# A change to a kernel

A Trainium2 kernel in Tile. Each change is traced through the code before it is run; then its result is given, and at the end why.

## The inputs

From the reference program:

~~~python
D_MODEL = 1024
BATCH = 1
SEQ = 1024
DEPTH = 2
N_MIXERS = 2
N_RET = (DEPTH + 1) // 2
N_S5 = DEPTH // 2
RET_HEADS = 4
RET_DK = D_MODEL // RET_HEADS
RET_DV = 2 * RET_DK
RET_QK = RET_HEADS * RET_DK
RET_V = RET_HEADS * RET_DV
RET_PROJ = 2 * RET_QK + 2 * RET_V
RET_CHUNK = 128
ROPE_BASE = 10000.0
S5_GROUP = 16
S5_GROUPS = D_MODEL // S5_GROUP
S5_STATE = 64
DT_MIN = 1e-3
DT_MAX = 1e-1
D_FF = 2816
CONV_W = 3
EPS = 1e-6
kernel_name = "hybrid_retention_s5_convffn_adaln"
~~~

The reference program's inputs, by name, type and shape:

~~~text
x: float32 [1, 1024, 1024]
c: float32 [1, 1024]
pos: int32 [1, 1024]
ada_w: float32 [2, 1024, 6144]
ada_b: float32 [2, 6144]
ret_w_in: float32 [1, 1024, 6144]
ret_w_out: float32 [1, 2048, 1024]
s5_w_in: float32 [1, 1024, 1024]
s5_lam_re: float32 [1, 64, 64]
s5_lam_im: float32 [1, 64, 64]
s5_log_dt: float32 [1, 64]
s5_b_re: float32 [1, 64, 64, 16]
s5_b_im: float32 [1, 64, 64, 16]
s5_c_re: float32 [1, 64, 16, 64]
s5_c_im: float32 [1, 64, 16, 64]
s5_d: float32 [1, 1024]
s5_w_glu: float32 [1, 1024, 2048]
ffn_w_up: float32 [2, 1024, 5632]
ffn_conv_w: float32 [2, 3, 1, 2816]
ffn_conv_b: float32 [2, 2816]
ffn_w_down: float32 [2, 2816, 1024]
final_norm_g: float32 [1024]
~~~

## The kernel

This version passes the check below. Parts that the changes do not touch are left out, as marked.

~~~python
import math
from contextlib import ExitStack
from functools import partial
import numpy as np
import concourse.bass as bass
import concourse.tile as tile
from concourse import mybir
from concourse._compat import with_exitstack
F32 = mybir.dt.float32
F32R = mybir.dt.float32r
I32 = mybir.dt.int32
AF = mybir.ActivationFunctionType
ALU = mybir.AluOpType
PSUM = bass.MemoryType.PSUM
P = 128
T = 1024
D = 1024
KT = D // P
HW = 512
# ... lines 20 to 25 left out
FF = 2816
NFF = FF // P
# ... lines 28 to 39 left out
C_ID = 0
# ... lines 41 to 70 left out
def trunk_kernel(ctx: ExitStack, tc: tile.TileContext, x, c, pos, ada_w, ada_b, ret_w_in, ret_w_out,
# ... lines 72 to 75 left out
    NS = 33
    slots_p = ctx.enter_context(tc.tile_pool(name="slots", bufs=1))
    w_p = ctx.enter_context(tc.tile_pool(name="w", bufs=5))
    a_p = ctx.enter_context(tc.tile_pool(name="ada", bufs=1))
    t_p = ctx.enter_context(tc.tile_pool(name="tmp", bufs=1))
    k_p = ctx.enter_context(tc.tile_pool(name="const", bufs=1))
    s_p = ctx.enter_context(tc.tile_pool(name="small", bufs=3))
    ps_p = ctx.enter_context(tc.tile_pool(name="ps", bufs=1, space=PSUM))
    V = nc.vector
    A = nc.scalar
    PE = nc.tensor
    GP = nc.gpsimd
    SP = nc.sync
    free = list(range(NS))
    where = {}
    def take(dt=F32, name="s", newest=False):
        i = free.pop(-1 if newest else 0)
        t = slots_p.tile([P, T], dt, tag=f"s{i}", name=name)
        where[id(t)] = (i, t)
        return t
    def drop(*ts):
        for t in ts:
            free.append(where.pop(id(t))[0])
    def bank(i, name="bk"):
        return ps_p.tile([P, HW], F32, tag=f"b{i}", name=name)
    class Rot:
        def __init__(self, ids):
            self.ids, self.i = ids, 0
# ... lines 104 to 107 left out
    def gp_tt(out, in0, in1, op):
        GP.tensor_tensor(out=out, in0=in0, in1=in1, op=op)
    def gp_ts(out, in0, c_):
        GP.tensor_scalar(out=out, in0=in0, scalar1=c_, scalar2=1.0, op0=ALU.mult, op1=ALU.mult)
    def hsl(h):
        return slice(h * HW, (h + 1) * HW)
    def f(ap):
        return ap.bitcast(F32)
    def cols8(w, c0):
        return w[:, c0:c0 + P].rearrange("(k p) n -> p k n", p=P)
    def weight_list():
        w = ret_w_in[0]
        for h in range(HEADS):
            for j in range(4):
                yield ("g", h, j), cols8(w, 4096 + h * DV + j * P), 8
            for j in range(2):
                yield ("q", h, j), cols8(w, h * DK + j * P), 8
            for j in range(2):
                yield ("k", h, j), cols8(w, 1024 + h * DK + j * P), 8
            for a in range(2):
                for kk in range(2):
                    c0 = 2048 + h * DV + a * 256
                    yield ("v", h, a, kk), w[kk * 512:(kk + 1) * 512, c0:c0 + 256].rearrange("(k p) n -> p k n", p=P), 4
        w = ret_w_out[0]
        for b in range(HEADS):
            for mp in range(4):
                yield ("ro", b, mp), w[b * DV:(b + 1) * DV, mp * 256:(mp + 1) * 256].rearrange("(k p) n -> p k n", p=P), 4
        yield from ffn_list(0)
        for j in range(8):
            yield ("si", j), cols8(s5_w_in[0], j * P), 8
        for m in range(8):
# ... lines 139 to 203 stand in the diff
    def bg(n=1):
        while n and bgq:
            try:
                next(bgq[0])
                n -= 1
            except StopIteration:
                bgq.pop(0)
    def tick(n=1):
        W.pump()
        bg(n)
    def bg_drain():
        while bgq:
            bg(1)
    cst = k_p.tile([P, C_END], F32, name="cst")
    A.dma_start(out=cst[:, 0:P], in_=const[:, 0:P])
    ident = cst[:, C_ID:C_ID + P]
# ... lines 220 to 224 left out
    A.activation(out=warm, in_=ones, func=AF.Silu)
    xnat = [take(F32, f"xnat{t}") for t in range(8)]
    def x_load(t):
        SP.dma_start(out=xnat[t], in_=x[0, t * P:(t + 1) * P, :])
    x_load(0)
    rows1 = t_p.tile([104, P], F32, tag="tB", name="rows1")
    A.dma_start(out=rows1[0:8], in_=c.rearrange("b (k p) -> (b k) p", p=P))
    A.dma_start(out=rows1[8:104], in_=ada_b.rearrange("l (m p) -> (l m) p", p=P))
    lam = t_p.tile([G, 4, SS], F32, tag="tE", name="lam")
    ldt = k_p.tile([G, 3], F32, name="ldt")
    A.dma_start(out=lam[:, 0, :], in_=lam_re[0])
    A.dma_start(out=lam[:, 1, :], in_=lam_im[0])
    A.dma_start(out=ldt[:, 0:1], in_=log_dt.rearrange("o g -> g o"))
# ... lines 238 to 244 left out
        A.activation(out=cond, in_=bk[:, 0:8], func=AF.Silu)
# ... lines 246 to 263 left out
        V.transpose(out=raw, in_=acc)
        V.reduce_sum(out=asum[:, l * 6 + m - 2, :], in_=raw.rearrange("p (c j) -> p c j", j=32), axis=mybir.AxisListType.X)
    def ada_fin(bk):
# ... lines 267 to 269 left out
        A.activation(out=one, in_=bk[0:32, 0:n], func=AF.Copy)
        yield
        yield
        raw = a_p.tile([P, D], F32, tag="ar", name="ar", bufs=2)
# ... lines 274 to 280 left out
        V.tensor_tensor(out=mods[:, 2:12, :], in0=raw[:, 0:80].rearrange("p (i k) -> p i k", k=8),
                        in1=adab[:, 16:96].rearrange("p (i k) -> p i k", k=8), op=ALU.add)
        V.tensor_scalar(out=mods[:, 4:11:3, :], in0=mods[:, 4:11:3, :], scalar1=1.0, scalar2=None, op0=ALU.add)
    def mod(l, m, kt):
        return mods[:, l * 6 + m, kt:kt + 1]
    def ada_bg(order, nb):
# ... lines 287 to 290 left out
                raws[i] = a_p.tile([P, D], F32, tag="ar", name="ar", bufs=2)
# ... lines 292 to 295 left out
        for i, (l, m, kt) in enumerate(seq):
            load(i + 1)
            if kt == 0:
                acc = a_p.tile([P, D], F32, tag="aacc", name="aacc")
            raw = raws.pop(i)
            ada_acc(GP, acc, raw, kt, kt == 0)
            yield
            if kt == 7:
                ada_fold(acc, raw, l, m)
        yield
        yield from ada_fin(nb())
    x_d = tc.dram_tile((8, P, T), F32, name="x_d")
    act_d = tc.dram_tile((HEADS * 4, P, T), F32, name="act_d")
    def plain(t, h):
        return t[:, hsl(h)]
    def chalf(t, h):
        return t.rearrange("p (t c) -> p t c", t=8)[:, :, h * 64:(h + 1) * 64]
    def chalf_n(t, h):
        return t.rearrange("p (t c) -> p c t", t=8)[:, h * 64:(h + 1) * 64, :]
    def as_sel(ap, sel):
        if sel is chalf:
            return ap.rearrange("p (t c) -> p t c", t=8)
# ... lines 318 to 323 stand in the diff
            self.acc = a_p.tile([P, 2, HW], F32, tag="aacc", name="nacc")
            self.sq = a_p.tile([P, 2, HW], F32, tag="ar", name="ar", bufs=2)
            self.n = 0
            self.xn = None
            self.run = []
        def add(self, h, m, xt, last=False):
            xv = self.sel(xt, h)
            acc = self.acc[:, h, :]
            if m == 0:
                A.activation(out=as_sel(acc, self.sel), in_=xv, func=AF.Square)
            else:
                sq = self.sq[:, self.n % 2, :]
                self.n += 1
                A.activation(out=as_sel(sq, self.sel), in_=xv, func=AF.Square)
                if last:
                    V.tensor_tensor(out=acc, in0=acc, in1=sq, op=ALU.add)
                else:
                    gp_tt(acc, acc, sq, ALU.add)
        def rstd(self, h, bk):
            for i in range(4):
                PE.matmul(bk[:, i:i + 1], lhsT=self.acc[:, h, i * P:(i + 1) * P], rhs=ones, start=True, stop=True)
            ve = s_p.tile([P, 4], F32, tag="ve", name="ve")
            V.tensor_scalar(out=ve, in0=bk[:, 0:4], scalar1=1.0 / D, scalar2=EPS, op0=ALU.mult, op1=ALU.add)
            rs = s_p.tile([P, 4], F32, tag="rs", name="rs")
            GP.tensor_tensor(out=rs, in0=ve, in1=mhalf, op=ALU.pow)
            return rs
        def steps(self, h, xs, l, ms, dst, bk_s, bk_r):
            rs = self.rstd(h, bank(bk_s))
            yield True
            br = bank(bk_r)
# ... lines 354 to 356 left out
            rb = as_sel(br, self.sel)
            if self.xn is None:
                t0 = a_p.tile([P, 2, HW], F32, tag="ar", name="ar", bufs=2)
# ... lines 360 to 362 left out
            for k in range(9):
                if k < 8:
# ... lines 365 to 368 left out
                    if k % 2:
                        V.scalar_tensor_tensor(out=xn, in0=xv, scalar=mod(l, ms + 1, k), in1=rb, op0=ALU.mult, op1=ALU.mult)
                        A.activation(out=self.sel(dst[k][0], h), in_=xn, func=AF.Identity, bias=mod(l, ms, k))
                    else:
                        V.tensor_tensor(out=xn, in0=xv, in1=rb, op=ALU.mult)
                        A.activation(out=xn, in_=xn, func=AF.Identity, scale=mod(l, ms + 1, k), bias=mod(l, ms, k))
                if k:
                    j = k - 1
                    xn = as_sel(self.xn[j % 4], self.sel)
                    hi, lo = self.sel(dst[j][0], h), self.sel(dst[j][1], h)
                    if j % 2:
                        V.scalar_tensor_tensor(out=lo, in0=xn, scalar=mod(l, ms, j), in1=f(hi), op0=ALU.add, op1=ALU.subtract)
                    else:
                        V.tensor_copy(hi, xn)
                        gp_tt(lo, xn, f(hi), ALU.subtract)
# ... lines 384 to 391 stand in the diff
                    if next(self.run[0]):
                        return
                    n -= 1
                except StopIteration:
                    self.run.pop(0)
        def flush(self):
            while self.run:
                self.step()
        def behind(self, m):
            if m and m != 2:
                self.step(2 if m in (5, 7) else 1)
        def lead(self, k):
            if k % 2 == 0:
# ... lines 405 to 414 stand in the diff
        o = as_sel(bk, sel)
        for k in ks:
            ah, al = sel(act[k][0], h), sel(act[k][1], h)
            mm3(o, wh[:, k, cols], wl[:, k, cols], ah, al, part[0] and k == ks[0], part[1] and k == ks[-1])
            if mid is not None and k == MID:
                mid()
    def gemm_group(bks, ws, act, h, sel, step):
        for kp in range(0, KT, 2):
            for bk, (wh, wl) in zip(bks, ws):
                for k in (kp, kp + 1):
                    mm3(as_sel(bk, sel), wh[:, k, :], wl[:, k, :], sel(act[k][0], h), sel(act[k][1], h), k == 0, k == 7)
            step(kp)
            step(kp + 1)
    def wrap_angle(ang, k, E, p=None):
        E.tensor_scalar(out=k, in0=ang, scalar1=INV_2PI, scalar2=MAGIC, op0=ALU.mult, op1=ALU.add)
        E.tensor_scalar(out=k, in0=k, scalar1=-MAGIC, scalar2=1.0, op0=ALU.add, op1=ALU.mult)
# ... lines 431 to 437 left out
        V.tensor_scalar(out=ang, in0=ang, scalar1=-PI_LO, scalar2=PI_LO, op0=ALU.max, op1=ALU.min)
# ... lines 439 to 443 left out
        A.activation(out=sin, in_=ang, func=AF.Sin, scale=sgn)
        V.scalar_tensor_tensor(out=k, in0=ang, scalar=-1.0, in1=ang, op0=ALU.mult, op1=ALU.max)
        A.activation(out=cos, in_=k, func=AF.Sin, scale=-1.0, bias=hpi)
# ... lines 447 to 452 left out
    def blk_load(b):
        ts = [take(F32, "blk") for _ in range(4)]
# ... lines 455 to 459 left out
    def blk_acc(b, between=None):
        ts = ada_blk.pop(b)
        if b % 2:
            acc = a_p.tile([P, 2, HW], F32, tag="ar", name="ar", bufs=2)
        else:
            acc = a_p.tile([P, 2, HW], F32, tag="aacc", name="bacc")
        ngp = 0 if b == 0 else 0
        part, tot = acc[:, 0, :], acc[:, 1, :]
        for kt in range(8):
            raw = ts[kt // 2][:, (kt % 2) * HW:(kt % 2 + 1) * HW]
# ... lines 470 to 494 left out
    junk = t_p.tile([P, T], F32, tag="tA", name="junk")
# ... lines 496 to 500 left out
        rs = s_p.tile([P, 4], F32, tag="rs", name="rs")
        bks = [bank(k) for k in range(8)]
# ... lines 503 to 516 left out
        V.tensor_scalar(out=ve, in0=ssq[:, h * 4:h * 4 + 4], scalar1=1.0 / D, scalar2=EPS, op0=ALU.mult, op1=ALU.add)
        GP.tensor_tensor(out=rs, in0=ve, in1=mhalf, op=ALU.pow)
# ... lines 519 to 523 left out
        br = bank(0)
# ... lines 525 to 531 left out
    A.activation(out=rbs[:, HW:T], in_=br, func=AF.Copy)
# ... lines 533 to 535 left out
    hT = []
# ... lines 537 to 565 left out
        cs = slice(i * 16, (i + 1) * 16)
        GP.tensor_tensor(out=lam[:, 2, cs], in0=ldt[:, 1:2].to_broadcast([G, 16]), in1=lam[:, 2, cs], op=ALU.pow)
    def blk_mm(b, j):
        wh, wl = ws[j]
# ... lines 570 to 583 left out
    ws = [W.get(("g", 0, j), more=(j > 0)) for j in range(3)]
    SP.dma_start(out=cst[:, P:C_END], in_=const[:, P:C_END])
    SP.dma_start(out=posi, in_=pos.to_broadcast([P, T]))
# ... lines 587 to 608 left out
            kang = t_p.tile([P, T], F32, tag="tB", name="kang")
# ... lines 610 to 614 left out
        A.dma_start(out=x_d[k], in_=xT[k])
# ... lines 616 to 624 left out
        rows2 = t_p.tile([96, P], F32, tag="tC", name="rows2")
        SP.dma_start(out=rows2[0:66], in_=ffn_conv_w[0].rearrange("k o (t p) -> (k o t) p", p=P))
        SP.dma_start(out=rows2[66:88], in_=ffn_conv_b[0:1].rearrange("l (t p) -> (l t) p", p=P))
        SP.dma_start(out=rows2[88:96], in_=final_g.rearrange("(k p) -> k p", p=P))
        rows3 = t_p.tile([88, P], F32, tag="tD", name="rows3")
        SP.dma_start(out=rows3[0:66], in_=ffn_conv_w[1].rearrange("k o (t p) -> (k o t) p", p=P))
        SP.dma_start(out=rows3[66:88], in_=ffn_conv_b[1:2].rearrange("l (t p) -> (l t) p", p=P))
        yield
        b1 = bank(6)
# ... lines 634 to 644 left out
        for hf in range(2):
# ... lines 646 to 655 left out
        for hf in range(2):
# ... lines 657 to 664 left out
                tmp = t_p.tile([P, 2, HW], F32, tag="tA", name="rtmp")
# ... lines 666 to 673 left out
        bk = GB()
# ... lines 675 to 683 left out
        A.activation(out=vt[:, 0:512], in_=bk, func=AF.Copy)
        V.tensor_tensor(out=vt[:, 512:1024], in0=bk, in1=f(vt[:, 0:512]), op=ALU.subtract)
# ... lines 686 to 696 left out
            H.pp = t_p.tile([P, 2, 2, P], F32R, tag="tD", name="pp")
            H.kk = t_p.tile([P, 2, 2, 256], F32R, tag="tB", name="kk")
            H.qq = t_p.tile([P, 2, 2, 2, P], F32R, tag="tC", name="qq")
        pf = H.pf[:, r, :]
        V.tensor_tensor(out=pf, in0=st[:, 0:P], in1=cst[:, C_MASK + H.h * P:C_MASK + (H.h + 1) * P], op=ALU.mult)
        ph, pl = H.pp[:, r, 0, :], H.pp[:, r, 1, :]
        V.tensor_copy(ph, pf)
        V.tensor_tensor(out=pl, in0=pf, in1=f(ph), op=ALU.subtract)
        H.P[ci] = (ph, pl)
# ... lines 706 to 732 left out
            H.on = t_p.tile([P, 2, HW], F32, tag="tA", name="on")
# ... lines 734 to 738 left out
        V.tensor_tensor(out=ve, in0=mv[:, 1:2], in1=cst[:, C_EPS + H.h:C_EPS + H.h + 1], op=ALU.add)
        rs = s_p.tile([P, 1], F32, tag="grs", name="grs")
        GP.tensor_tensor(out=rs, in0=ve, in1=mhalf[:, 0:1], op=ALU.pow)
# ... lines 742 to 760 left out
        ci, ob, mv, rs = H.n
        r = ci % 2
        nb = s_p.tile([P, 1], F32, tag="gnb", name="gnb")
        V.scalar_tensor_tensor(out=nb, in0=mv[:, 0:1], scalar=-1.0, in1=rs, op0=ALU.mult, op1=ALU.mult)
        A.activation(out=H.on[:, r, :], in_=ob, func=AF.Identity, scale=rs, bias=nb)
# ... lines 766 to 772 left out
        V.tensor_tensor(out=sg, in0=sg, in1=tb.rearrange("p (v t) -> p v t", v=4), op=ALU.mult)
# ... lines 774 to 803 left out
    def tt(o, a, b, op):
        V.tensor_tensor(out=o, in0=a, in1=b, op=op)
# ... lines 806 to 872 left out
        def put(o, w, src):
            SP.dma_start(out=s5p_d[:, :, o:o + w].rearrange("j p w -> p j w"), in_=src)
# ... lines 875 to 1052 left out
    RA = Rot([2, 3, 4, 5, 0, 1])
# ... lines 1054 to 1070 left out
    for h in range(HEADS):
# ... lines 1072 to 1090 left out
        for ci in range(NCH):
# ... lines 1092 to 1094 left out
            if late is not None:
                s3(H, late)
                late = None
# ... lines 1098 to 1125 left out
            if h == HEADS - 1 and ci == NCH - 3:
                late = ci
# ... lines 1128 to 1135 left out
    bgq.append(load_act(1, nxt))
    for mp in (2, 3):
        ro_unit(act, 0, mp)
    for b in range(1, HEADS):
        bg_drain()
        for a_, b_ in act:
            drop(a_, b_)
        act = nxt
        if b + 1 < HEADS:
            nxt = []
            bgq.append(load_act(b + 1, nxt))
            for mp in range(4):
                ro_unit(act, b, mp)
# ... lines 1149 to 1239 stand in the diff
            for i, ff in enumerate(ffs):
                wh, wl = ws[i]
# ... lines 1242 to 1265 stand in the diff
            bks = {m: DB() for m in ms}
            for i, ff in enumerate(ffs):
                wh, wl = ws[i]
                for m in ms:
                    mm3(bks[m], wh[:, 0, m * P:(m + 1) * P], wl[:, 0, m * P:(m + 1) * P],
                        acts[ff][0][:, hsl(hf)], acts[ff][1][:, hsl(hf)], i == 0, i == 3)
                if i < 1:
                    nrm.step(1)
                if i:
                    W.done()
                    W.pump()
                if i == 3:
                    nrm.step(2)
            W.done()
            return bks
        def down_part(m, c0, nc):
            bk = DB()
            sel = lambda t: t[:, hsl(c0 // 64)].rearrange("p (t c) -> p t c", t=8)[:, :, c0 % 64:c0 % 64 + nc]
            o = bk[:, 0:8 * nc].rearrange("p (t c) -> p t c", t=8)
            for i, ff in enumerate(ffs):
                wh, wl = ws[i]
# ... lines 1287 to 1292 left out
    def finish0(dm, dg):
        nonlocal hT, nrm
        hT = []
        nrm = Norm(chalf)
        for hf in range(2):
            last = {}
            for m in range(8):
                v = chalf(xs[m], hf)
                if hf and m == 6:
                    last = dg((6, 7), 1)
                xadd(v, as_sel(last[m], chalf) if m in last else dm(m, hf * 64, 64), mod(0, 5, m), v)
                nrm.add(hf, m, xs[m], last=(m == 7))
                if hf:
                    A.dma_start(out=x_d[m], in_=xs[m])
                if m % 2 and not last:
                    tick()
# ... lines 1309 to 1316 stand in the diff
        SP.dma_start(out=d["P1"], in_=p1_d[j])
        SP.dma_start(out=d["C"], in_=cs_d[j, 0])
        SP.dma_start(out=d["S"], in_=cs_d[j, 1])
    def s5_load_u(j):
        u = S5[j]["U"] = take(F32, "U")
        SP.dma_start(out=u.rearrange("p (g c) -> p g c", g=8),
                     in_=u_d[j].rearrange("(g i) t c -> (i t) g c", i=GI))
    def s5_swap(j):
        p1, p2 = (S5[j][nm].rearrange("p (g s q) -> p g s q", g=8, s=2) for nm in ("P1", "P2"))
        for i in range(2):
            GP.tensor_scalar(out=p2[:, :, i, :], in0=p1[:, :, 1 - i, :], scalar1=1.0, scalar2=1.0,
# ... lines 1328 to 1336 left out
    us, wi = {}, {}
# ... lines 1338 to 1352 left out
    def s5_p(j):
        d = S5[j]
        for hf in range(2):
# ... lines 1356 to 1360 left out
            C, S = d["C"][:, hsl(hf)], d["S"][:, hsl(hf)]
# ... lines 1362 to 1369 left out
            lo, up_ = slice(0, P - 1), slice(1, P)
# ... lines 1371 to 1483 left out
    xs = [take(F32, f"x{k}") for k in range(8)]
# ... lines 1485 to 1490 left out
    W.pump()
    glu_part(("gb", 1), range(0, 7))
    y_split(7)
    W.pump()
    gh = k_p.tile([P, 8], F32, name="gh")
    V.tensor_scalar(out=gh, in0=mods[:, 8, :], scalar1=0.5, scalar2=None, op0=ALU.mult)
    gt = t_p.tile([P, 2, HW], F32, tag="tB", name="gt")
    gv = t_p.tile([P, 2, HW], F32, tag="tC", name="gv")
    nrm = None
    def glu_out(m, hf, ba, bb):
        th, v = gt[:, hf, :], gv[:, hf, :]
        A.activation(out=th, in_=bb, func=AF.Tanh, scale=0.5)
        V.scalar_tensor_tensor(out=v, in0=th, scalar=1.0, in1=ba, op0=ALU.add, op1=ALU.mult)
# ... lines 1504 to 1515 stand in the diff
            bs = []
            for nm in ("gb", "ga"):
                if m == 0 or (m == 1 and nm == "gb"):
                    if hf == 0:
                        glu_part((nm, m), range(7, 8))
                    bs.append(gbank.pop(((nm, m), hf)))
                else:
                    if hf == 0:
                        wg[nm, m] = W.get((nm, m), more=(m < 2 or nm == "ga"))
                    bs.append(glu_half(wg[nm, m], hf))
            glu_out(m, hf, *bs[::-1])
            W.pump()
        if m < 2:
            W.done(2)
    for hf in range(2):
        for m in (6, 7):
            bs = []
            for nm in ("gb", "ga"):
                if hf == 0:
                    wg[nm, m] = W.get((nm, m), more=(m == 7 or nm == "ga"))
                    W.pump()
                i = 2 * (m - 6) + (nm == "ga")
                bs.append(glu_half(wg[nm, m], hf, nrm.step if i > 1 else None))
                if hf:
                    W.done()
                    W.pump()
                nrm.step(3 if hf and i == 3 else 1)
# ... lines 1543 to 1549 stand in the diff
        xn = [take(F32, f"xn{k}") for k in range(8)]
        nat = [take(F32, "nat") for _ in range(8)]
        R = RA
        def rstd(i0, n, bk):
            for i in range(n):
                PE.matmul(bk[:, i:i + 1], lhsT=acc[:, (i0 + i) * P:(i0 + i + 1) * P], rhs=ones, start=True, stop=True)
            ve = s_p.tile([P, 4], F32, tag="ve", name="ve")
            V.tensor_scalar(out=ve[:, 0:n], in0=bk[:, 0:n], scalar1=1.0 / D, scalar2=EPS, op0=ALU.mult, op1=ALU.add)
            rs = s_p.tile([P, 4], F32, tag="rs", name="rs")
            GP.tensor_tensor(out=rs[:, 0:n], in0=ve[:, 0:n], in1=mhalf[:, 0:n], op=ALU.pow)
            return rs
# ... lines 1561 to 1572 left out
        for part, (c0, nc_) in enumerate(((0, 64), (64, 32), (96, 32))):
            n = nc_ * 8
            tok = slice(c0 * 8, c0 * 8 + n)
            for m in range(8):
                bk = dm(m, c0, nc_)
                if jobs and m == part:
                    first = jobs[0][0]
                    rs = rstd(first, len(jobs) // 2, bank(6 + part % 2))
# ... lines 1581 to 1585 left out
                else:
                    s_ = sq[:, m % 2, 0:n]
                    A.activation(out=s_, in_=xv, func=AF.Square)
                    if m == 7:
                        V.tensor_tensor(out=acc[:, tok], in0=acc[:, tok], in1=s_, op=ALU.add)
                    else:
                        gp_tt(acc[:, tok], acc[:, tok], s_, ALU.add)
                (V if m == 7 else GP).tensor_scalar(out=xv, in0=xv, scalar1=fing[:, m:m + 1], scalar2=1.0,
                                                    op0=ALU.mult, op1=ALU.mult)
                if m > 2:
                    for _ in range(-(-len(jobs) // (8 - m))):
                        i, hb = jobs.pop(0)
                        evac(i, hb, turned(i, hb, R()), rs[:, i - first:i - first + 1])
            i0 = c0 // 16
            jobs = [(i0 + i, hb) for i in range(nc_ // 16) for hb in range(2)]
        B = [turned(i, 0, bank(i - 6)) for i in (6, 7)]
        rs = rstd(6, 2, bank(7))
# ... lines 1603 to 1609 stand in the diff
def build(arrays):
    import concourse.bacc as bacc
    nc = bacc.Bacc("TRN2", target_bir_lowering=False, num_devices=1, dynamic_dma_scratch_size=1024)
    args = []
    for name in _INS + ["const"]:
        a = arrays[f"in_{name}"]
        args.append(nc.dram_tensor(f"in_{name}", a.shape, mybir.dt.from_np(a.dtype), kind="ExternalInput").ap())
    args.append(nc.dram_tensor("out_0", (1, T, D), F32, kind="ExternalOutput").ap())
    with tile.TileContext(nc) as tc:
        trunk_kernel(tc, *args)
# ... lines 1620 to 1627 left out
~~~

## The check

Each version is built for the chip and then run in the instruction-level simulator with its race detector on. The run must end, and the outputs must be finite and agree with the reference within bounds. A version can fail by a data race, a semaphore race, a deadlock, NaN or inf, wrong values, a read of memory that it has not written, or a refusal by the build. The simulator fills memory that was never written with NaN and refuses most reads of bytes that still belong to an earlier tile. Tile gives a tile its slot at its first write; tiles of one tag take their slots in the order in which the code first writes them, while other ready work may be reordered; a deadlock over slots is found when the kernel is built. The race detector takes semaphore waits and drains, with what follows from them, as order. Queue order serves between TensorE's matmuls and transposes, except in the row-tile case below; on another engine it does not order a compute instruction's write after an earlier compute instruction's read, whatever the distance. It also counts as data races, when nothing orders them, two engines on one PSUM bank and 32-partition quadrant, reads included; two matmuls from different row tiles of one tiling mode into one bank and quadrant; and two Pool instructions in which different Q7 cores both read or both write the same 16 partitions, the cores being counted from each operand's start partition. A wait on an engine's compute instruction covers its earlier compute instructions. Most reads of SBUF or PSUM bytes last written under another tensor's name are refused, padding included.

## Change 1, to the kernel above

~~~diff
--- before.py
+++ after.py
@@ -139,65 +139,155 @@
             yield ("gb", m), cols8(s5_w_glu[0], D + m * P), 8
             yield ("ga", m), cols8(s5_w_glu[0], m * P), 8
         yield from ffn_list(1)
-    NB = NFF // 2
+    LEADS = 4
+    GROUPS = ((0, 4), (4, 8), (8, 12), (12, 15), (15, 18), (18, 22))
+    Q7 = ("A11", "S2", "S3", "S1", "A22", "A12", "S4")
+    Q5 = ("S2", "S3", "S1", "A22", "S4")
     def ffn_list(l):
         wu, wd = ffn_w_up[l], ffn_w_down[l]
-        for b in range(NB + 1):
-            if b < NB:
-                for ff in (2 * b, 2 * b + 1):
-                    yield ("ug", l, ff), cols8(wu, FF + ff * P), 8
-                    yield ("uv", l, ff), cols8(wu, ff * P), 8
-            if b == NB:
-                dn = range(2 * NB - 4, 2 * NB)
-            elif 0 < b < NB - 1:
-                dn = range(2 * b - 2, 2 * b)
-            else:
-                dn = ()
-            for ff in dn:
-                yield ("dn", l, ff), wd[ff * P:(ff + 1) * P, :].rearrange("p (o n) -> p o n", o=1), 1
+        for ff in range(LEADS):
+            yield ("uv", l, ff), cols8(wu, ff * P), 8
+        for ff in range(NFF):
+            yield ("up", l, ff), (cols8(wu, FF + ff * P), cols8(wu, ff * P)), Q5 if ff < LEADS else Q7
+        for ff in range(NFF):
+            yield ("dn", l, ff), wd[ff * P:(ff + 1) * P, :].rearrange("p (o n) -> p o n", o=1), 1
     class Stream:
         RAW = 3
-        BUFS = 5
+        RING = 5
         def __init__(self):
-            self.items = list(weight_list())
+            self.loads_, self.items = [], []
+            for key, ap, k in weight_list():
+                first = len(self.loads_)
+                if isinstance(k, int):
+                    self.loads_.append((ap, k))
+                    self.items.append((key, "w", first, k))
+                else:
+                    self.loads_ += [(a, 8) for a in ap]
+                    self.items += [(key + (q,), q, first, k) for q in k]
             self.raw, self.hl = {}, {}
-            self.nd = self.nsp = self.ng = self.use = 0
+            self.nd = self.nsp = self.ng = self.used = 0
+            self.live = []
+            self.out = {"whi": 0, "wlo": 0}
+            self.turn = 0
+            self.tmp = None
+            self.spare = 0
+            self.pre = set()
         def loads(self, upto=None):
-            top = min(self.nsp + self.RAW, len(self.items))
-            if upto is not None:
-                top = min(top, upto)
-            while self.nd < top:
-                _, ap, k = self.items[self.nd]
+            while self.nd < min(self.used + self.RAW, len(self.loads_) if upto is None else upto):
+                ap, k = self.loads_[self.nd]
                 r = w_p.tile([P, T], F32, tag="wr", name="wr", bufs=self.RAW)
                 SP.dma_start(out=r.rearrange("p (k n) -> p k n", k=k), in_=ap)
                 self.raw[self.nd] = r
                 self.nd += 1
+        def ring(self, tag):
+            assert self.out[tag] < self.RING, (tag, self.nsp)
+            self.out[tag] += 1
+            return w_p.tile([P, T], F32R, tag=tag, name=tag, bufs=self.RING)
+        def quarter(self, i):
+            _, q, first, qs = self.items[i]
+            if q == "S1":
+                return self.tmp
+            r = self.raw[first + (q in ("A11", "A12", "S2", "S4"))]
+            return r[:, HW:T] if q in ("A12", "A22", "S4") else r[:, 0:HW]
+        def sums(self, i, which):
+            _, _, first, _ = self.items[i]
+            if (first, which) in self.pre:
+                return
+            self.pre.add((first, which))
+            v = self.raw[first + 1]
+            a11, a12 = v[:, 0:HW], v[:, HW:T]
+            if which == "S1":
+                g = self.raw[first]
+                a21, a22 = g[:, 0:HW], g[:, HW:T]
+                gp_tt(self.tmp, a21, a22, ALU.add)
+                gp_tt(a21, a11, a21, ALU.subtract)
+            elif which == "S2":
+                gp_tt(a11, self.tmp, a11, ALU.subtract)
+            else:
+                gp_tt(a12, a12, a11, ALU.subtract)
+        def ready(self, i):
+            if i < len(self.items) and self.items[i][1] != "w" and self.tmp is not None:
+                _, q, first, qs = self.items[i]
+                if first + 1 < self.nd:
+                    if q == qs[0]:
+                        self.sums(i, "S1")
+                    if q == "S2":
+                        self.sums(i, "S2")
+                    if q == "S4":
+                        self.sums(i, "S4")
+        def can(self):
+            if self.nsp >= len(self.items):
+                return False
+            _, q, first, _ = self.items[self.nsp]
+            if q == "w":
+                if self.extra(self.nsp):
+                    return self.spare > 0 and len(free) > 1
+                return max(self.out.values()) < self.RING
+            return self.tmp is not None and self.out[("whi", "wlo")[self.turn]] < self.RING
+        def extra(self, i):
+            key = self.items[i][0]
+            return key[0] == "dn" and key[2] % 8 > 4 and key[2] < GROUPS[-1][0]
         def split(self, later=None):
             i = self.nsp
-            if i not in self.raw:
+            _, q, first, k = self.items[i]
+            self.loads()
+            if q == "w":
+                r = self.raw.pop(first)
+                if self.extra(i):
+                    self.spare -= 1
+                    hi, lo = take(F32R, "whx"), take(F32R, "wlx")
+                    held = (hi, lo)
+                else:
+                    hi, lo = self.ring("whi"), self.ring("wlo")
+                    held = ("whi", "wlo")
+                A.activation(out=hi, in_=r, func=AF.Copy)
+                low = lambda: V.tensor_tensor(out=lo, in0=r, in1=f(hi), op=ALU.subtract)
+                low() if later is None else later.append(low)
+                self.hl[i] = (hi.rearrange("p (k n) -> p k n", k=k), lo.rearrange("p (k n) -> p k n", k=k), held)
+                self.used += 1
+                self.nsp += 1
+            else:
+                tag = ("whi", "wlo")[self.turn]
+                self.turn ^= 1
+                t = self.ring(tag)
+                self.ready(i)
+                src = self.quarter(i)
+                hi, lo = t[:, 0:HW], t[:, HW:T]
+                A.activation(out=hi, in_=src, func=AF.Copy)
+                V.tensor_tensor(out=lo, in0=src, in1=f(hi), op=ALU.subtract)
+                self.hl[i] = (hi.rearrange("p (k n) -> p k n", k=4), lo.rearrange("p (k n) -> p k n", k=4), (tag,))
+                if q in ("A22", "S4"):
+                    self.used += 1
+                    self.raw.pop(first + (q == "S4"))
+                self.nsp += 1
                 self.loads()
-            r = self.raw.pop(i)
-            _, _, k = self.items[i]
-            hi = w_p.tile([P, T], F32R, tag="whi", name="whi", bufs=self.BUFS)
-            lo = w_p.tile([P, T], F32R, tag="wlo", name="wlo", bufs=self.BUFS)
-            A.activation(out=hi, in_=r, func=AF.Copy)
-            low = lambda: V.tensor_tensor(out=lo, in0=r, in1=f(hi), op=ALU.subtract)
-            low() if later is None else later.append(low)
-            self.hl[i] = (hi.rearrange("p (k n) -> p k n", k=k), lo.rearrange("p (k n) -> p k n", k=k))
-            self.nsp += 1
+                self.ready(i + 1)
+        def free_one(self):
+            held = self.live.pop(0)
+            for h in held:
+                if isinstance(h, str):
+                    self.out[h] -= 1
+                else:
+                    drop(h)
+            self.spare += not isinstance(held[0], str)
         def get(self, key, n=1, more=False):
+            if not more:
+                while self.live:
+                    self.free_one()
             while self.nsp < self.ng + n:
                 self.split()
             assert self.items[self.ng][0] == key, (self.items[self.ng][0], key)
             got = [self.hl.pop(self.ng + i) for i in range(n)]
             self.ng += n
-            self.use = n + (self.use if more else 0)
+            self.live += [g[2] for g in got]
+            got = [g[:2] for g in got]
             return got if n > 1 else got[0]
         def done(self, n=1):
-            self.use -= n
+            for _ in range(n):
+                self.free_one()
         def pump(self):
             self.loads()
-            if self.nsp < min(self.ng + self.BUFS - self.use, len(self.items)):
+            if self.can():
                 self.split()
     W = Stream()
     bgq = []
@@ -318,6 +408,27 @@
         if sel is chalf_n:
             return ap.rearrange("p (c t) -> p c t", t=8)
         return ap
+    class Halves:
+        def __init__(self, name):
+            self.name, self.spare, self.of, self.left = name, [], {}, {}
+        def get(self):
+            if not self.spare:
+                t = take(F32, self.name)
+                self.left[id(t)] = 2
+                for i in range(2):
+                    v = t[:, i * HW:(i + 1) * HW]
+                    self.of[id(v)] = (v, t)
+                    self.spare.append(v)
+            return self.spare.pop(0)
+        def put(self, v):
+            _, t = self.of.pop(id(v))
+            self.left[id(t)] -= 1
+            if not self.left[id(t)]:
+                drop(t)
+    class Blocks:
+        def __init__(self):
+            self.fh, self.lh, self.th = Halves("hf"), Halves("hl"), Halves("ht")
+            self.f, self.b1, self.b2, self.t1, self.t2, self.t3, self.t4 = [], [], [], [], [], [], []
     class Norm:
         def __init__(self, sel):
             self.sel = sel
@@ -384,8 +495,75 @@
                 yield
             if h == 1:
                 drop(self.extra)
+        def steps_s(self, h, xs, l, ms, S, bk_s, bk_r):
+            rs = self.rstd(h, bank(bk_s))
+            yield True
+            br = bank(bk_r)
+            for i in range(4):
+                PE.matmul(br[:, i * P:(i + 1) * P], lhsT=rs[:, i:i + 1].to_broadcast([P, P]), rhs=ident,
+                          start=True, stop=True)
+            rb = as_sel(br, self.sel)
+            def shifted(k, o):
+                V.tensor_tensor(out=as_sel(o, self.sel), in0=self.sel(xs[k], h), in1=rb, op=ALU.mult)
+                A.activation(out=o, in_=o, func=AF.Identity, scale=mod(l, ms + 1, k), bias=mod(l, ms, k))
+            def parts(src, dst, pool=False):
+                t = take(F32R, "hs")
+                hi, lo = t[:, 0:HW], t[:, HW:T]
+                A.activation(out=hi, in_=src, func=AF.Copy)
+                if pool:
+                    gp_tt(lo, src, f(hi), ALU.subtract)
+                else:
+                    V.tensor_tensor(out=lo, in0=src, in1=f(hi), op=ALU.subtract)
+                dst.append((hi, lo, t))
+            yield
+            if h == 0:
+                for k in range(9):
+                    if k < 8:
+                        S.f.append(S.fh.get())
+                        shifted(k, S.f[k])
+                    if k:
+                        parts(S.f[k - 1], S.b1, pool=not k % 2)
+                    yield
+                return
+            t0 = a_p.tile([P, 2, HW], F32, tag="ar", name="ar", bufs=2)
+            low, high, t2 = [], [], []
+            for j in range(5):
+                if j < 4:
+                    low.append(S.lh.get())
+                    high.append(S.lh.get())
+                    shifted(j, low[j])
+                    shifted(j + 4, high[j])
+                    drop(xs[j], xs[j + 4])
+                    yield
+                if j:
+                    i = j - 1
+                    t1 = t0[:, i % 2, :]
+                    t2.append(S.th.get())
+                    V.tensor_tensor(out=t1, in0=low[i], in1=S.f[i], op=ALU.subtract)
+                    V.tensor_tensor(out=t2[i], in0=high[i], in1=t1, op=ALU.subtract)
+                    S.fh.put(S.f[i])
+                    parts(t1, S.t1)
+                    parts(t2[i], S.t2)
+                    yield
+            for i in range(4):
+                V.tensor_tensor(out=low[i], in0=high[i], in1=low[i], op=ALU.subtract)
+                parts(low[i], S.t3)
+                S.lh.put(low[i])
+                yield
+            for i in range(4):
+                V.tensor_tensor(out=t2[i], in0=S.f[i + 4], in1=t2[i], op=ALU.subtract)
+                parts(t2[i], S.t4)
+                S.fh.put(S.f[i + 4])
+                S.th.put(t2[i])
+                yield
+            for i in range(4):
+                parts(high[i], S.b2)
+                S.lh.put(high[i])
+                yield
         def start(self, *args):
             self.run.append(self.steps(*args))
+        def start_s(self, *args):
+            self.run.append(self.steps_s(*args))
         def step(self, n=1):
             while n and self.run:
                 try:
@@ -405,10 +583,10 @@
                 self.step(3)
     def new_h(n=8):
         return [(take(F32R, "hh"), take(F32R, "hl")) for _ in range(n)]
-    def mm3(bk, lh, ll, rh, rl, first, last):
-        PE.matmul(bk, lhsT=lh, rhs=rh, start=first, stop=False)
-        PE.matmul(bk, lhsT=lh, rhs=rl, start=False, stop=False)
-        PE.matmul(bk, lhsT=ll, rhs=rh, start=False, stop=last)
+    def mm3(bk, lh, ll, rh, rl, first, last, skip=False):
+        PE.matmul(bk, lhsT=lh, rhs=rh, start=first, stop=False, skip_group_check=skip)
+        PE.matmul(bk, lhsT=lh, rhs=rl, start=False, stop=False, skip_group_check=skip)
+        PE.matmul(bk, lhsT=ll, rhs=rh, start=False, stop=last, skip_group_check=skip)
     def gemm(bk, w, act, h, cols=slice(0, P), sel=plain, mid=None, ks=None, part=(True, True)):
         wh, wl = w
         ks = ks or range(len(act))
@@ -1149,91 +1327,195 @@
         else:
             ws = W.get(("ro", b, 0), 4)
             nrm = Norm(chalf)
-            hT = []
+            SB = Blocks()
             for hf in range(2):
                 for m in range(8):
                     ro_half(ws[m // 2], act, b, m, hf)
                     nrm.add(hf, m, xs[m], last=(m == 7))
+                    if hf:
+                        A.dma_start(out=x_d[m], in_=xs[m])
                     if m % 2:
                         if hf:
                             W.done()
                         tick()
                     if hf:
                         nrm.behind(m)
-                nrm.start(hf, xs, 0, 3, hT, 6, 7)
+                nrm.start_s(hf, xs, 0, 3, SB, 6, 7)
     for a_, b_ in act:
         drop(a_, b_)
-    def ffn(l, finish, extra):
+    ff_d = [tc.dram_tile((NFF, P, T), F32, name=f"ff{l}_d") for l in range(2)]
+    def ffn(l, finish, SB, behind=None):
+        nonlocal xs
         UB = DB = RA
-        E = []
-        for tag in ("tA", "tD"):
-            e = t_p.tile([P, 1280], F32, tag=tag, name="E")
-            e3 = e.rearrange("p (t c) -> p t c", c=P)
-            GP.memset(e3[:, 0:2, 0:1], 0.0)
-            E.append(e3)
-        t1 = t_p.tile([P, 2, HW], F32, tag="tB", name="t1")
-        t2 = t_p.tile([P, 2, HW], F32, tag="tC", name="t2")
-        acts = {}
-        def up_mm(w, hf):
-            bk = UB()
-            gemm(bk, w, hT, hf, sel=chalf, mid=bg)
-            return bk
-        def gate_out(bk, ff, hf):
-            e = E[ff % 2]
-            b3 = as_sel(bk, chalf)
-            A.activation(out=e[:, 2:10, hf * 64:(hf + 1) * 64], in_=b3, func=AF.Copy)
+        f_d = ff_d[l]
+        e = t_p.tile([P, 1280], F32, tag="tA", name="E")
+        E = e.rearrange("p (t c) -> p t c", c=P)
+        GP.memset(E[:, 0:2, 0:1], 0.0)
+        ta = t_p.tile([P, 2, HW], F32, tag="tB", name="t1")
+        ts = t_p.tile([P, 2, HW], F32, tag="tC", name="t2")
+        tu = t_p.tile([P, 2, HW], F32, tag="tD", name="tu")
+        sq = a_p.tile([P, 2, HW], F32, tag="aacc", name="aacc")
+        pb = [2, 3, 4, 5, 0, 1]
+        held = {}
+        def new_bank():
+            i = pb.pop(0)
+            t = bank(i)
+            held[id(t)] = (i, t)
+            return t
+        def free_bank(t):
+            pb.append(held.pop(id(t))[0])
+        def product(bk, w, act, first, last=True):
+            hi, lo = w
+            for k in range(4):
+                mm3(bk, hi[:, k, :], lo[:, k, :], act[k][0], act[k][1], first and k == 0, last and k == 3, True)
+        def small(hf):
             n = 64 - hf
-            A.activation(out=e[:, 0:2, hf * 64 + 1:hf * 64 + 1 + n], in_=b3[:, 6:8, 0:n], func=AF.Copy)
-        def val_out(bk, ff, hf):
+            A.activation(out=E[:, 0:2, hf * 64 + 1:hf * 64 + 1 + n], in_=E[:, 8:10, hf * 64:hf * 64 + n], func=AF.Copy)
+        def conv(ff, hf):
             w0_, w1_, w2_, cb = convp(l, ff)
-            e = E[ff % 2]
             cs = slice(hf * 64, (hf + 1) * 64)
-            a, s_ = t1[:, hf, :], t2[:, hf, :]
+            a, s_ = ta[:, hf, :], ts[:, hf, :]
             a3 = as_sel(a, chalf)
-            V.tensor_scalar(out=a3, in0=e[:, 2:10, cs], scalar1=w2_, scalar2=None, op0=ALU.mult)
-            V.scalar_tensor_tensor(out=a3, in0=e[:, 1:9, cs], scalar=w1_, in1=a3, op0=ALU.mult, op1=ALU.add)
-            V.scalar_tensor_tensor(out=a3, in0=e[:, 0:8, cs], scalar=w0_, in1=a3, op0=ALU.mult, op1=ALU.add)
+            A.activation(out=a3, in_=E[:, 2:10, cs], func=AF.Copy, scale=w2_)
+            V.scalar_tensor_tensor(out=a3, in0=E[:, 1:9, cs], scalar=w1_, in1=a3, op0=ALU.mult, op1=ALU.add)
+            V.scalar_tensor_tensor(out=a3, in0=E[:, 0:8, cs], scalar=w0_, in1=a3, op0=ALU.mult, op1=ALU.add)
             A.activation(out=s_, in_=a, func=AF.Silu, bias=cb)
-            V.tensor_tensor(out=s_, in0=s_, in1=bk, op=ALU.mult)
-            if ff not in acts:
-                acts[ff] = (take(F32R, "fh"), take(F32R, "fl"))
-            hi, lo = acts[ff]
-            A.activation(out=hi[:, hsl(hf)], in_=s_, func=AF.Copy)
-            V.tensor_tensor(out=lo[:, hsl(hf)], in0=s_, in1=f(hi[:, hsl(hf)]), op=ALU.subtract)
-        def up(b):
-            for ff in (2 * b, 2 * b + 1):
-                wg = W.get(("ug", l, ff))
-                for hf in range(2):
-                    gate_out(up_mm(wg, hf), ff, hf)
-                    tick()
-                wv = W.get(("uv", l, ff))
-                for hf in range(2):
-                    val_out(up_mm(wv, hf), ff, hf)
-                    tick()
+        stores = []
+        def store():
+            for ff in stores:
+                A.dma_start(out=f_d[ff], in_=ts.rearrange("p h n -> p (h n)"))
+            stores.clear()
+        def pair(ff, val0=None, u=None, after=lambda i: None):
+            def q(name):
+                return W.get(("up", l, ff, name))
+            def next_(i):
+                W.pump()
+                bg(1)
+            if val0 is None:
+                u = tu[:, ff % 2, :]
+                b1 = new_bank()
+                product(b1, q("A11"), SB.b1[0:4], True)
+                next_(0)
+                A.activation(out=u, in_=b1, func=AF.Copy)
+                after(0)
+            b2 = new_bank()
+            product(b2, q("S2"), SB.t2, True)
+            next_(1)
+            tt(u, u, b2, ALU.add)
+            free_bank(b2)
+            after(1)
+            store()
+            b4 = new_bank()
+            product(b4, q("S3"), SB.t3, True)
+            next_(2)
+            g1 = E[:, 2:10, 64:128]
+            tt(g1, as_sel(u, chalf), as_sel(b4, chalf), ALU.add)
+            after(2)
+            b3 = new_bank()
+            product(b3, q("S1"), SB.t1, True)
+            next_(3)
+            tt(g1, g1, as_sel(b3, chalf), ALU.add)
+            small(1)
+            after(3)
+            product(b4, q("A22"), SB.t4, False)
+            next_(4)
+            tt(E[:, 2:10, 0:64], as_sel(u, chalf), as_sel(b4, chalf), ALU.add)
+            free_bank(b4)
+            small(0)
+            conv(ff, 0)
+            after(4)
+            if val0 is None:
+                product(b1, q("A12"), SB.b1[4:8], False)
+                next_(5)
+            conv(ff, 1)
+            tt(ts[:, 0, :], ts[:, 0, :], b1 if val0 is None else val0, ALU.mult)
+            if val0 is None:
+                free_bank(b1)
+                after(5)
+            product(b3, q("S4"), SB.b2, False)
+            next_(6)
+            tt(u, u, b3, ALU.add)
+            free_bank(b3)
+            tt(ts[:, 1, :], ts[:, 1, :], u, ALU.mult)
+            stores.append(ff)
+            after(6)
         def lead():
-            ws, late = [], {}
-            for i in range(4):
-                ws.append(W.get(("uv" if i % 2 else "ug", l, i // 2), more=(i > 0)))
+            ws = []
+            for i in range(LEADS):
+                ws.append(W.get(("uv", l, i), more=(i > 0)))
                 W.pump()
-            for hf in range(2):
-                for grp in ((0, 1, 2, 3),) if hf == 0 else ((0, 1), (2, 3)):
-                    bks = [UB() for _ in grp]
-                    def step(k):
-                        if hf == 0:
-                            nrm.lead(k)
-                        else:
-                            nrm.step()
-                            if k in late:
-                                late.pop(k)()
-                    gemm_group(bks, [ws[i] for i in grp], hT, hf, chalf, step)
-                    for i, bk in zip(grp, bks):
-                        run = partial(val_out if i % 2 else gate_out, bk, i // 2, hf)
-                        if hf:
-                            run()
-                            W.done()
-                            tick()
-                        else:
-                            late[(0, 4, 1, 6)[i]] = run
+            bks = [new_bank() for _ in ws]
+            us = take(F32, "us")
+            v0 = [take(F32, "v0") for _ in range(2)]
+            uu = [tu[:, 0, :], tu[:, 1, :], us[:, 0:HW], us[:, HW:T]]
+            vv = [t[:, i * HW:(i + 1) * HW] for t in v0 for i in range(2)]
+            for kp in range(0, KT, 2):
+                for i, (bk, (wh, wl)) in enumerate(zip(bks, ws)):
+                    for k in (kp, kp + 1):
+                        mm3(bk, wh[:, k, :], wl[:, k, :], SB.b1[k][0], SB.b1[k][1], k == 0, k in (3, 7), True)
+                    if kp == 2:
+                        A.activation(out=uu[i], in_=bk, func=AF.Copy)
+                nrm.step(3)
+            for bk, v in zip(bks, vv):
+                A.activation(out=v, in_=bk, func=AF.Copy)
+                free_bank(bk)
+            return us, v0, uu, vv
+        us, v0, uu, vv = lead()
+        W.tmp = sq[:, 0, :]
+        for i in range(3):
+            nrm.step(4)
+            W.pump()
+        nrm.flush()
+        for ff in range(LEADS):
+            pair(ff, vv[ff], uu[ff])
+        drop(us, *v0)
+        acts, raw, xin = {}, {}, []
+        def preload():
+            for ff in range(NFF):
+                while len(free) < 3:
+                    yield
+                raw[ff] = take(F32, "fr")
+                SP.dma_start(out=raw[ff], in_=f_d[ff])
+                yield
+                hi, lo = take(F32R, "fh"), take(F32R, "fl")
+                A.activation(out=hi, in_=raw[ff], func=AF.Copy)
+                V.tensor_tensor(out=lo, in0=raw[ff], in1=f(hi), op=ALU.subtract)
+                acts[ff] = (hi, lo)
+                drop(raw.pop(ff))
+                yield
+        pre = preload()
+        tmp = take(F32, "sq")
+        W.tmp = tmp[:, 0:HW]
+        if behind is not None:
+            bgq.append(behind)
+        for ff in range(LEADS, NFF - 1):
+            pair(ff)
+        def last(i):
+            for _, _, t in {0: SB.b1[0:4], 1: SB.t2, 2: SB.t3, 3: SB.t1, 4: SB.t4, 5: SB.b1[4:8], 6: SB.b2}[i]:
+                drop(t)
+            if i == 0:
+                xs[:] = [None] * 8
+            for _ in range(2):
+                if len(xin) < 8 and len(free) > 3:
+                    k = len(xin)
+                    xin.append(take(F32, f"x{k}"))
+                    SP.dma_start(out=xin[k], in_=x_d[k])
+            if i > 0:
+                next(pre)
+                next(pre)
+        pair(NFF - 1, after=last)
+        store()
+        drop(tmp)
+        W.tmp = None
+        while len(xin) < 8:
+            k = len(xin)
+            xin.append(take(F32, f"x{k}"))
+            SP.dma_start(out=xin[k], in_=x_d[k])
+        xs[:] = xin
+        W.spare = 3
+        def feed(ff):
+            while ff not in acts:
+                next(pre)
         def down_mm(ws, ffs, m, hf):
             bk = DB()
             n = len(ffs)
@@ -1242,24 +1524,23 @@
                 mm3(bk, wh[:, 0, m * P:(m + 1) * P], wl[:, 0, m * P:(m + 1) * P],
                     acts[ff][0][:, hsl(hf)], acts[ff][1][:, hsl(hf)], i == 0, i == n - 1)
             return bk
-        lead()
-        for b in range(NB - 2):
-            up(b + 1)
-            ffs = (2 * b, 2 * b + 1)
-            ws = W.get(("dn", l, ffs[0]), 2)
+        for a_, b_ in GROUPS[:-1]:
+            ffs = tuple(range(a_, b_))
+            ws = W.get(("dn", l, a_), b_ - a_)
+            feed(b_ - 1)
             for m in range(8):
                 for hf in range(2):
                     bk = down_mm(ws, ffs, m, hf)
                     v = chalf(xs[m], hf)
                     xadd(v, as_sel(bk, chalf), mod(l, 5, m), v)
-                if extra or m % 2:
-                    tick()
+                    tick(2)
+                    next(pre, None)
             for ff in ffs:
                 drop(*acts.pop(ff))
-        up(NB - 1)
+        while W.live:
+            W.free_one()
+        feed(NFF - 1)
         bg_drain()
-        for p_, q_ in hT:
-            drop(p_, q_)
         ffs = tuple(range(NFF - 4, NFF))
         ws = W.get(("dn", l, ffs[0]), 4)
         def down_group(ms, hf):
@@ -1309,8 +1590,7 @@
                 if hf and m < 6:
                     nrm.behind(m)
             nrm.start(hf, xs, 1, 0, hT, 6, 7)
-    bgq.append(s5_weights())
-    ffn(0, finish0, True)
+    ffn(0, finish0, SB, s5_weights())
     S5 = {}
     def s5_load_p(j):
         d = S5[j] = {nm: take(F32, nm) for nm in ("P1", "P2", "C", "S")}
@@ -1504,12 +1784,14 @@
         xv = chalf(xs[m], hf)
         xadd(xv, as_sel(v, chalf), gh[:, m:m + 1], xv)
         nrm.add(hf, m, xs[m], last=(m == 7))
+        if hf:
+            A.dma_start(out=x_d[m], in_=xs[m])
     R6 = Rot([6, 7] + [0, 1, 2, 3, 4, 5] * 8)
     def glu_half(w, hf, mid=None):
         bk = R6()
         gemm(bk, w, yl[hf], 0, sel=whole, mid=mid)
         return bk
-    hT = []
+    SB = Blocks()
     nrm = Norm(chalf)
     for m in range(6):
         for hf in range(2):
@@ -1543,7 +1825,7 @@
             glu_out(m, hf, *bs[::-1])
         for _, _, t in yl[hf]:
             drop(t)
-        nrm.start(hf, xs, 1, 3, hT, 6, 7)
+        nrm.start_s(hf, xs, 1, 3, SB, 6, 7)
     def finish1(dm, dg):
         acc = a_p.tile([P, T], F32, tag="aacc", name="facc")
         sq = a_p.tile([P, 2, HW], F32, tag="ar", name="ar", bufs=2)
@@ -1603,7 +1885,7 @@
         B = [B[0], turned(6, 1, bank(2)), B[1], turned(7, 1, bank(3))]
         for (i, hb), bk in zip(jobs, B):
             evac(i, hb, bk, rs[:, i - 6:i - 5])
-    ffn(1, finish1, False)
+    ffn(1, finish1, SB)
 _INS = ["x", "c", "pos", "ada_w", "ada_b", "ret_w_in", "ret_w_out", "s5_w_in", "s5_lam_re", "s5_lam_im",
         "s5_log_dt", "s5_b_re", "s5_b_im", "s5_c_re", "s5_c_im", "s5_d", "s5_w_glu", "ffn_w_up",
         "ffn_conv_w", "ffn_conv_b", "ffn_w_down", "final_norm_g"]
~~~

### Trace

1. The diff, hunk by hunk.
 - `ffn_list` yields 4 "uv" items, then per ff an "up" pair of raws with `Q5` (ff<4) or `Q7`, then "dn".
 - `Stream` gets RING=5 for tags whi/wlo, raw ring wr (3), a scratch `self.tmp`, and the set `self.pre`.
 - `Halves`/`Blocks` hand out half slots.
 - `steps_s` makes b1, t1..t4, b2 from tags s0..s32, with banks 6 and 7.
 - `mm3` gains `skip`.
 - The retention output and GLU sections store xs to `x_d` and call `start_s`.
 - `ffn` is rewritten: tiles on tA, tB, tC, tD and aacc (`sq`), banks 0-5, DRAM `ff_d`, reload of xs, and down groups.

2. Is the algebra a correct product? The gate raw is `first`, the value raw `first+1`. `tmp = a21+a22` is S1, `a21 = a11-a21` is S3, `a11 = tmp-a11` is S2, `a12 = a12-a11` is S4. The activations give t1=B12-B11, t2=B22-t1, t3=B22-B12, and t4=`S.f[i+4]-t2`, the negated usual T4. In `pair`, u=A11·B11+S2·t2, g1=u+S3·t3+S1·t1 (gate, half 1), then `product(b4, q("A22"), SB.t4, False)` adds the negated term, giving gate half 0. b1 gains A12·B21 (value half 0), and u+b3 with S4·B22 gives value half 1. All four match the Winograd form, so the formulas are right.

3. Do in-place sums overwrite a source before it is split? Q7 is A11,S2,S3,S1,A22,A12,S4. S1's sum, made when A11 becomes next, rewrites only a21, which appears only as S3. S2's sum is called by `self.ready(i + 1)` after A11's split. S4's sum follows A12's split. Q5 omits A11 and A12, which `lead` has already multiplied. Within one pair the order holds, provided `self.tmp` is the same tile throughout.

4. Slots, out of 33, at the norm's second half in the first ffn. After the j loop: b1 8, t1 and t2 8, `fh` 2 (f[4:8]), `lh` 4, `th` 2, `us`+`v0` 3, which is 27. t3 adds 4 (low and high share a slot, so nothing returns): 31. For t4, i=0 gives 32, i=1 gives 33 and then returns two, i=2 gives 32, i=3 gives 33 and then 31. b2 takes one and returns one each time: 31. The peak is exactly 33, and `free.pop` never meets an empty list here.

5. PSUM. `lead` takes banks 2,3,4,5; `pair` holds at most b1, b2, b4 or b1, b4, b3, out of six. The norm uses 6 and 7. In `lead`, a bank read after kp==2 is extended later without `start`. The Trainium skill's PSUM page says a synchronised mid-group read is allowed and that a matmul without `first_mm` accumulates where the bit is set. Nothing else starts a group in that bank meanwhile, so the partial sums survive.

6. `E`. Columns 0 of rows 0:2 come from the memset; `small(0)` writes columns 1:65 and `small(1)` columns 65:128, each after the rows 8:10 they copy. `conv(ff,0)` and `conv(ff,1)` both run after both calls. No column is read unwritten.

7. How far does the stream run ahead in `lead`? The first `get` frees everything live; four "uv" items then stand at out = (4,4). `can()` for an "up" item needs `self.tmp is not None`, which is false until `W.tmp = sq[:, 0, :]`. The three pumps that follow: whi 4<5, split S2 of ff 0; wlo 4<5, split S3; whi is 5, refused. The lookahead is 2.

8. Does that lookahead stay at 2 over pairs 0-3? Pair 0: `get(S2)` frees the four "uv" tiles, so out is (1,1), and lookahead is 1; `next_(1)` pumps one split, back to 2. With `val0` given, `pair` makes five gets and five pumps (1,2,3,4,6). Few ring tiles are out, so every pump splits. At each pair's end two items of the next pair are already split.

9. Pair 3, the last one before the scratch changes, by hand. At entry S2 and S3 of ff 3 are split.
 - get S2, pump splits S1.
 - get S3, pump splits A22.
 - get S1, pump splits S4; its `self.ready(i + 1)` meets A11 of ff 4, `q == qs[0]`, and calls `sums(i, "S1")`.
 - get A22, pump splits A11 of ff 4, and `ready` makes S2's sum.
 - get S4, pump splits S2 of ff 4.
 Is `first + 1 < self.nd` met in the third line? With base = `first` of ff 3, after S4's split `used` is base+2, `loads` brings nd to base+5, and ff 4 needs base+3 < base+5. Yes. So S1 of ff 4 is written into `sq[:, 0, :]`, and `(first, "S1")` enters `self.pre`.

10. What follows the loop? `drop(us, *v0)`, then `tmp = take(F32, "sq")` and `W.tmp = tmp[:, 0:HW]`. No line copies `sq` into the new tile. Pair 4 begins: get A11, `next_(0)` splits S3 from the gate raw, which is fine. Get S2, `next_(1)` splits S1: `self.ready(i)` does nothing, because q is neither `qs[0]`, S2 nor S4, and `quarter` returns `self.tmp`, now the slot tile.

11. Has anyone written that slot tile under this name? Its only writer is `gp_tt(self.tmp, a21, a22, ALU.add)`. For ff 4 it already ran, on `sq`, and `self.pre` prevents a repeat. For ff 5 it runs only when A11 of ff 5 is next, after S4 of ff 4 has split, which is later than S1. So `A.activation(out=hi, in_=src, func=AF.Copy)` and the VectorE subtract for S1 of ff 4 read a fresh tile, whose bytes are either an earlier tile's or unwritten. This is followed by no rescue.

12. Could a different lookahead avoid it? The switch is safe only if no sum of ff 4 is made before it. Steps 7 to 9 rest on printed counts alone; `bgq` work in that stretch is not what pumps W. In the second ffn `W.tmp = None` has been restored and the same sequence repeats. Reordering by the scheduler cannot change which tile the code names.

13. Remaining places. `preload` holds the S.b1 slots' replacements only after `last` drops them. `store` reads `ts` after both halves are multiplied and before the next pair's `conv` rewrites it. `x_d` is written before xs is dropped and read back in `last`. None of these precedes step 11. The s5 weights generator's lines are left out.

14. Weighing. The certain fault is the scratch switch: S1 of ff 4 was computed in `sq` but is read from the new `tmp`, unwritten when read. It holds on every schedule and comes early in the first ffn. NaN would be only a consequence; the refusal of the read comes first. The forecast is a read of memory that was not written under that name.

Verdict before the run: it reads memory that it has not written, or goes out of bounds (chance of passing: 4 in 100).

### Result

The version read memory that it had not written, or went out of bounds.

~~~text
RuntimeError: Attempt to read data for sbuf tensor sq_8405 (id: 882) accessed memory that's potentially conflicting with
  - hl_7898 (line 93, id: 831)
~~~

## Trying a fix

Steps 9 to 11 found it: `sq_8405` is the slot tile from `take(F32, "sq")`, read as S1 of ff 4 while its bytes still belong to the retention's `hl_7898`. The sum lies in the aacc tile, so the switch must carry it over.

~~~diff
--- before.py
+++ after.py
@@ -1486,4 +1486,5 @@
         pre = preload()
         tmp = take(F32, "sq")
+        V.tensor_copy(tmp[:, 0:HW], sq[:, 0, :])
         W.tmp = tmp[:, 0:HW]
         if behind is not None:
~~~

The fp32 copy gives the new tile S1 of ff 4 under its own name, before its split and in both ffn calls. S2 was already formed from the old tile, and later sums rewrite the new one. No slot is added, and the aacc tile is last read before `behind` is queued. What remains is a fault in the unrun later parts: background tiles, the reload of `xs`, or rounding of the Winograd sums. Chance of passing: 77 in 100.

The patched version passed the check.

The pass confirms that the copy cures the fault in both `ffn` calls, since S1 of ff 4 reaches the tile it is read from; the version was not run on a chip. "the retention's" is false: `hl_7898` comes from `Halves("hl")`, whose third slot heads `free` once the `b2` parts are made. The patch gives up nothing but one VectorE copy per call. The forecast's background tiles guess at left-out lines.

## Why change 1 failed

The check's stated rule decides: most reads of bytes last written under another tensor's name are refused, this one included. Before the change no such scratch existed: `split` took its source from `self.raw.pop(i)`, the tile that the load had filled, so each read named its own writer.

By the code a chip would split leftover bytes instead of S1 and give wrong products (not run).

The trace in hindsight. The forecast was right, by the real cause. Steps 9 to 11 decided it and hold. Step 5 is false in "holds at most b1, b2, b4": `free_bank(b2)` precedes `b4 = new_bank()`, so b2 and b4 are never held together, and the most is three, b1, b4 and b3. The slot recount in step 4, 27, 31 and a peak of 33, holds. Step 11's doubt between earlier or unwritten bytes is settled: earlier ones. Step 12 is false in "safe only if no sum of ff 4 is made before it": a lookahead deep enough to have also split S1 of ff 4 from `sq` before the switch would avoid the fault too, and the patched version makes that sum before the switch, copies it and passes. Step 13 is false in "None of these precedes step 11": the `x_d` writes and the `store` calls in pairs 1 to 3 come earlier, though no fault there was shown. Step 13 leaves the s5 weights generator unseen; the patched version passed with it in place, and no second fault showed.

To carry over. When a prefetching stream keeps its scratch in one attribute that is reassigned partway, count how far ahead it has already computed at the reassignment, and check that each later read uses a tile that holds that item's result.
